# A change to a kernel

A Trainium2 kernel in Tile for eight cores. Each change is traced through the code before it is run; then its result is given, and at the end why.

## The inputs

From the reference program:

~~~python
D_MODEL = 1024
BATCH = 1
SEQ = 256
DEPTH = 2
N_META = 16
EPS = 1e-6
MASK_VALUE = -1e30
SWA_HEADS = 8
SWA_KV_HEADS = 2
SWA_HEAD_DIM = 64
SWA_WINDOW = 128
SWA_BLOCK = 128
MLA_HEADS = 8
MLA_Q_LORA = 384
MLA_KV_LORA = 256
MLA_NOPE_DIM = 64
MLA_ROPE_DIM = 32
MLA_V_DIM = 64
MLA_QUERY_BLOCK = 128
ROPE_THETA = 10000.0
ATTN_ALIGN = 128
ATTN_SPLITS = (SWA_HEADS * SWA_HEAD_DIM, SWA_KV_HEADS * SWA_HEAD_DIM, SWA_KV_HEADS * SWA_HEAD_DIM,
               MLA_Q_LORA, MLA_KV_LORA, MLA_ROPE_DIM)
ATTN_IN = sum(ATTN_SPLITS)
ATTN_MIX = SWA_HEADS * SWA_HEAD_DIM + MLA_HEADS * MLA_V_DIM
GLA_HEADS = 4
GLA_KEY_DIM = D_MODEL // 2
GLA_VALUE_DIM = D_MODEL
GLA_HEAD_K = GLA_KEY_DIM // GLA_HEADS
GLA_HEAD_V = GLA_VALUE_DIM // GLA_HEADS
GLA_GATE_RANK = 16
GLA_GATE_TAU = 16.0
GLA_CHUNK = 64
GLA_SPLITS = (GLA_KEY_DIM, GLA_KEY_DIM, GLA_VALUE_DIM, GLA_VALUE_DIM, GLA_GATE_RANK)
GLA_IN = sum(GLA_SPLITS)
PEER_N_KEYS = 128
PEER_EXPERTS = PEER_N_KEYS ** 2
~~~

The reference program's inputs, by name, type and shape, before any split over the cores:

~~~text
x: bfloat16 [1, 256, 1024]
meta_tokens: bfloat16 [16, 1024]
attn_norm: bfloat16 [1, 1024]
attn_w_in: bfloat16 [1, 1024, 1440]
mla_q_norm: bfloat16 [1, 384]
mla_w_uq: bfloat16 [1, 384, 768]
mla_kv_norm: bfloat16 [1, 256]
mla_w_ukv: bfloat16 [1, 256, 1024]
swa_sinks: bfloat16 [1, 8]
attn_w_out: bfloat16 [1, 1024, 1024]
gla_norm: bfloat16 [1, 1024]
gla_w_in: bfloat16 [1, 1024, 3088]
gla_w_gate: bfloat16 [1, 16, 512]
gla_b_gate: bfloat16 [1, 512]
gla_out_norm: bfloat16 [1, 256]
gla_w_out: bfloat16 [1, 1024, 1024]
ffn_norm: bfloat16 [2, 1024]
peer_w_query: bfloat16 [2, 1024, 1024]
peer_sub_keys: bfloat16 [2, 2, 128, 64]
peer_u: bfloat16 [2, 16384, 1024]
peer_v: bfloat16 [2, 16384, 1024]
final_norm: bfloat16 [1024]
~~~

## The kernel

This version passes the check below. Parts that the changes do not touch are left out, as marked.

~~~python
import ml_dtypes
import numpy as np
import concourse.bass as bass
from concourse import mybir
from concourse.kernels.custom_comms.mesh import tile_mesh_allgather_device, tile_mesh_alltoall_device
F32, BF, U32 = mybir.dt.float32, mybir.dt.bfloat16, mybir.dt.uint32
ACT = mybir.ActivationFunctionType
ALU = mybir.AluOpType
AX = mybir.AxisListType
G = [list(range(8))]
EPS = 1e-6
NEG = -1e30
_ALL = ("core_a", "core_b", "hbm")
def input_shard_spec():
    return {
# ... lines 16 to 24 left out
def _tables():
    pos = np.arange(272, dtype=np.float32)
    inv = (np.float32(10000.0) ** (-np.arange(0, 32, 2, dtype=np.float32) / np.float32(32))).astype(np.float32)
    ang = (pos[None, :] * inv[:, None]).astype(np.float32)
    c, s = np.cos(ang).astype(np.float32), np.sin(ang).astype(np.float32)
    cs = np.concatenate([c, c, -s, s], 0).astype(np.float32)
# ... lines 31 to 33 left out
    b = np.zeros((128, 1578), np.float32)
# ... lines 35 to 51 left out
def kernel(tc, ins, outs, dbg=None):
    nc = tc.nc
    V, S, P, GP = nc.vector, nc.scalar, nc.tensor, nc.gpsimd
# ... lines 55 to 58 left out
        if dbg is not None and name in dbg:
            GP.dma_start(out=dbg[name][tuple(slice(0, n) for n in ap.shape)], in_=ap)
    ET = mybir.EngineType
    with (tc.sbuf_pool(name="sb", bufs=1) as sb, tc.psum_pool(name="ps", bufs=1) as psp,
# ... lines 63 to 65 left out
        def enter(name):
            leave()
            cm = tc.tile_pool(name=name, bufs=1, reuse_waits="tile")
# ... lines 69 to 74 left out
        PERS = {"tb", "gst0", "gst", "gv0", "gv", "identf", "iot", "ones", "onef", "epst", "wi", "wg_b", "wgf", "hT0", "h1", "h3",
                "p0h2", "p1h2", "p0xa", "glxa", "p1xa", "ue"}
        def t(shape, dt, name, tag=None, bufs=None):
            kw = {"tag": tag or name}
            if bufs:
                kw["bufs"] = bufs
            pool = sb if name in PERS or name.startswith(("un", "skr", "skT", "wq", "uT", "vt", "wout")) else cur[0]
            return pool.tile(shape, dt, name=name, **kw)
        def ps(shape, name, tag="mm", bufs=3, dt=F32):
            return psp.tile(shape, dt, name=name, tag=tag, bufs=bufs)
# ... lines 85 to 88 left out
        xt0 = t([128, 1024], BF, "xt0")
# ... lines 90 to 93 left out
        v2 = lambda ap: ap.rearrange("(a b) -> a b", b=128)
        win = ins["attn_w_in"][0].rearrange("(a p) c -> p a c", p=128)
        w3 = t([128, 8, 768], BF, "wout_a", tag="wout")[:]
        xT = t([128, 8, 272], BF, "xT")
        w12 = t([128, 8, 192], BF, "w12")
        S.dma_start(out=tb[:, 0:402], in_=tb_d[:, 0:402])
        nc.sync.dma_start(out=xo[0:32, :], in_=ins["x"][0, bass.ds(pid * 32, 32), :])
        nc.sync.dma_start(out=xo[32:34, :], in_=ins["meta_tokens"][bass.ds(pid * 2, 2), :])
        S.dma_start(out=gst0[:], in_=v2(ins["attn_norm"][0]))
        for d in (0, 4):
            S.dma_start(out=w3[:, d:d + 4, 0:672], in_=win[:, d:d + 4, 768:1440])
        S.dma_start(out=xm[:], in_=ins["meta_tokens"][:, :])
        nc.sync.dma_start(out=xt0[:], in_=ins["x"][0, 0:128, :])
        nc.sync.dma_start(out=xt1[:], in_=ins["x"][0, 128:256, :])
        nc.sync.dma_start(out=w12[:, :, 0:64], in_=win[:, :, bass.ds(pid * 64, 64)])
        nc.sync.dma_start(out=w12[:, :, 64:128], in_=win[:, :, bass.ds(pid // 4 * 64 + 512, 64)])
        nc.sync.dma_start(out=w12[:, :, 128:192], in_=win[:, :, bass.ds(pid // 4 * 64 + 640, 64)])
        gst = t([47, 128], BF, "gst")
        row = 0
        def grow(ap, n):
            nonlocal row
            GP.dma_start(out=gst[row:row + n, :], in_=ap)
            row += n
            return row - n
        g_qn = grow(v2(ins["mla_q_norm"][0]), 3)
        g_kn = grow(v2(ins["mla_kv_norm"][0]), 2)
        g_f0 = grow(v2(ins["ffn_norm"][0]), 8)
        g_gl = grow(v2(ins["gla_norm"][0]), 8)
        g_f1 = grow(v2(ins["ffn_norm"][1]), 8)
        g_fi = grow(v2(ins["final_norm"][:]), 8)
        g_on = grow(v2(ins["gla_out_norm"][0]), 1)
        g_bg = grow(v2(ins["gla_b_gate"][0]), 1)
        NG = row
        cso = t([64, 34], F32, "cso")
        nc.sync.dma_start(out=cso[:, 0:32], in_=cs_d[:, bass.ds(pid * 32 + 16, 32)])
        nc.sync.dma_start(out=cso[:, 32:34], in_=cs_d[:, bass.ds(pid * 2, 2)])
        sk_raw = [t([128, 2, 64], BF, f"skr{l}") for l in range(2)]
        nc.sync.dma_start(out=tb[:, 402:], in_=tb_d[:, 402:])
        uq = t([128, 3, 128], BF, "uq")
        nc.sync.dma_start(out=uq[:, :, 0:96], in_=ins["mla_w_uq"][0].rearrange("(a p) c -> p a c", p=128))
        ukv = t([128, 2, 128], BF, "ukv")
        nc.sync.dma_start(out=ukv[:], in_=ins["mla_w_ukv"][0].rearrange("(a p) c -> p a c", p=128))
# ... lines 136 to 138 left out
        nc.sync.dma_start(out=sink[:], in_=ins["swa_sinks"][0:1, 0:1].to_broadcast([128, 1]))
        idb = tb[:, 0:128]
        ones = t([128, 128], BF, "ones")
        V.memset(ones[:], 1.0)
        onef = t([128, 128], F32, "onef")
        V.memset(onef[:], 1.0)
        epst = t([128, 1], F32, "epst")
        V.memset(epst[:], EPS)
        identf = t([128, 128], F32, "identf")
        V.tensor_copy(identf[:], idb)
        iot = t([128, 128, 16], BF, "iot")
        V.memset(w3[:, :, 704:768], 0.0)
        def after(x, y):
            tc.add_manual_dep(x.ins, y.ins.name, mybir.DependencyInfo(mybir.DependencyClass.Sync, mybir.DependencyReason.DATA), reason="load pacing")
# ... lines 153 to 161 left out
        def load_rows(L, dst, src, step, i0=0, i1=None):
# ... lines 163 to 173 left out
        class Flip:
# ... lines 175 to 186 left out
            def turn(self):
                if self.i == 16:
                    return
                i = self.i
                self.i += 1
                src = self.ue[:, i] if i < self.ne else self.un[i]
                pp = self.pp[i] = ps([128, 8, 128], f"up{self.l}_{i}", tag="tr", bufs=2, dt=BF)
                for d in range(8):
                    P.transpose(pp[:, d, :], src[:, d * 128:(d + 1) * 128], idb)
            def take(self, eng="H"):
                if self.k == self.i:
                    return
                i = self.k
                self.k += 1
                pp = self.pp.pop(i)
                if eng == "H":
                    eng = "VA"[i % 2]
                if eng == "A":
                    S.copy(self.uT[:, i], pp[:])
                else:
                    V.tensor_copy(self.uT[:, i], pp[:])
            def step(self, n=1, eng="H"):
                for _ in range(n):
                    self.turn()
                    self.take(eng)
        def drain(g):
            for _ in g:
                pass
        bc = lambda ap, n: ap.unsqueeze(2).to_broadcast([128, ap.shape[1], n])
        r8 = lambda ap: ap.rearrange("p (r t) -> p r t", r=8)
        KT = ((0, 16), (16, 128), (144, 128))
# ... lines 218 to 221 left out
        def fill(n):
            for _ in range(n):
                P.matmul(warm[:, 0:384], ones[:], tb[:, 0:384], start=True, stop=True)
# ... lines 225 to 244 left out
        lsend = t([128, 7, 2, 34], BF, "lsend")
        GP.memset(lsend[:, 5], 0.0)
        vp = t([128, 2, 3, 128], F32, "vp")
        GP.memset(vp[:], 0.0)
        def flip_x(j):
            c0, n = KT[j]
            pp = ps([128, 8, 128], f"xp{j}", tag="tr", bufs=2, dt=BF)
            for d in range(8):
                P.transpose(pp[:, d, 0:n], XS[j][:, d * 128:(d + 1) * 128], idb[0:n, 0:n])
            return xT[:, :, c0:c0 + n], pp[:, :, 0:n]
        lp = ps([128, 6, 34], "lp", tag="acc", bufs=2)
        for d0 in (0, 4):
            V.tensor_copy(w3[:, d0:d0 + 4, 672:688], w3[:, d0:d0 + 4, 656:672])
            V.tensor_copy(w3[:, d0:d0 + 4, 688:704], w3[:, d0:d0 + 4, 640:656])
            for i in (0, 1, 2, 3, 4, 5):
                for part in (xoh, xol):
                    if i == 0 and d0 == 0 and part is xol:
                        fill(3)
                    for d in range(d0, d0 + 4):
                        P.matmul(lp[:, i, :], w3[:, d, i * 128:(i + 1) * 128], part[:, d, :],
                                 start=d == 0 and i == 0 and part is xoh, stop=d == 7 and i == 5 and part is xol, skip_group_check=True)
            if d0 == 0:
                mop = ps([128, 34], "mop")
                P.matmul(mop[:], onef[:], sdo[:], start=True, stop=True)
                fill(1)
                mo = t([128, 34], F32, "mo")
                V.tensor_scalar(mo[:], mop[:], 1.0 / 1024, EPS, ALU.mult, ALU.add)
                eo = t([128, 34], F32, "eo")
                V.tensor_scalar(eo[:], mo[:], EPS, None, ALU.mult)
                lmo = t([128, 34], F32, "lmo")
                S.activation(lmo[:], mo[:], ACT.Ln)
                rxo = t([128, 34], F32, "rxo")
                S.activation(rxo[:], lmo[:], ACT.Exp, scale=-0.5)
                S.copy(lsend[:, 6].rearrange("p a t -> p (a t)").bitcast(F32), rxo[:])
        gvp = ps([128, 48], "gvp", dt=BF)
        P.transpose(gvp[:, 0:NG], gst[0:NG, :], idb[0:NG, 0:NG])
        lsq = t([128, 5, 34], F32, "lsq")
        S.activation(lsq[:], lp[:, 0:5, :], ACT.Square)
        wh = t([128, 8, 192], BF, "wh")
        wl = t([128, 8, 192], BF, "wl")
        def whi(d):
            S.activation(wh[:, d, :], w12[:, d, :], ACT.Copy, scale=gv0[:, d:d + 1])
        def wlo(d):
            return V.scalar_tensor_tensor(wl[:, d, :], w12[:, d, :], gv0[:, d:d + 1], wh[:, d, :], ALU.mult, ALU.subtract)
        for d in range(3):
            whi(d)
        gv = t([128, 48], F32, "gv")
        V.tensor_copy(gv[:, 0:NG], gvp[:, 0:NG])
        ka_ = t([64, 34], F32, "kra")
        V.tensor_tensor(ka_[:], lp[0:64, 5, :], rxo[0:64, :], ALU.mult)
        lsd = t([128, 2, 34], F32, "lsd")
        V.tensor_reduce(lsd[:, 0, :], lsq[:, 0:3].rearrange("p d t -> p t d"), AX.X, ALU.add)
        V.tensor_tensor(lsd[:, 1, :], lsq[:, 3, :], lsq[:, 4, :], ALU.add)
        kb_ = t([64, 34], F32, "krb")
        V.tensor_tensor(kb_[:], ka_[:], cso[:], ALU.mult)
        lg = t([128, 5, 34], F32, "lg")
        V.tensor_tensor(lg[:], lp[:, 0:5, :], bc(gv[:, g_qn:g_qn + 5], 34), ALU.mult)
        x1 = flip_x(1)
        x2 = flip_x(2)
        lsp = ps([128, 2, 34], "lsp")
        P.matmul(lsp[:], onef[:], lsd[:], start=True, stop=True)
        kc_ = t([32, 34], F32, "krc")
        V.tensor_tensor(kc_[:], kb_[0:32, :], kb_[32:64, :], ALU.add)
# ... lines 308 to 312 left out
        S.activation(lln[:], lf[:], ACT.Ln)
        lr = t([128, 2, 34], F32, "lr")
        S.activation(lr[:], lln[:], ACT.Exp, scale=-0.5)
        V.tensor_copy(lsend[0:32, 5, 0, :], kc_[:])
        V.tensor_copy(x1[0][:, 4:8], x1[1][:, 4:8])
        x0 = flip_x(0)
        fill(10)
        V.tensor_copy(x2[0], x2[1])
        V.tensor_tensor(lsend[0:32, 5, 1, :], kc_[:], lsend[0:32, 5, 0, :], ALU.subtract)
        lx = t([128, 5, 34], F32, "lx")
        V.tensor_tensor(lx[:, 0:3], lg[:, 0:3], lr[:, 0:1, :].to_broadcast([128, 3, 34]), ALU.mult)
        V.tensor_tensor(lx[:, 3:5], lg[:, 3:5], lr[:, 1:2, :].to_broadcast([128, 2, 34]), ALU.mult)
        V.tensor_copy(lsend[:, 0:5, 0, :], lx[:])
        V.tensor_tensor(lsend[:, 0:5, 1, :], lx[:], lsend[:, 0:5, 0, :], ALU.subtract)
        lrx = t([128, 8, 7, 2, 34], BF, "lrx")
        tile_mesh_allgather_device(tc, lrx[:].rearrange("p r a b t -> p r (a b t)"), lsend[:].rearrange("p a b t -> p (a b t)"),
                                   "R p f -> S p R f", replica_groups=G)
        GP.iota(iot[:], pattern=[[1, 128], [0, 16]], base=0, channel_multiplier=0, allow_small_or_imprecise_dtypes=True)
        V.tensor_copy(*x0)
        fl0 = Flip(0)
        L0 = Loads(None, 2)
        fl0.load(L0, 0, 4)
        for d in range(3, 8):
            whi(d)
        p1 = ps([128, 272], "p1")
        for d in range(8):
            wi_ = wlo(d)
            if d == 0:
                L0.q = [wi_] * 3
            P.matmul(p1[:], wh[:, d, 0:128], xT[:, d, :], start=d == 0, stop=False)
            P.matmul(p1[:], wl[:, d, 0:128], xT[:, d, :], start=False, stop=d == 7)
            if d in (1, 3, 5, 7):
                fl0.step(1, "A")
        wout = t([128, 8, 1024], BF, "wout0", tag="wout")
        wsrc = ins["attn_w_out"][0].rearrange("(b h p) n -> b p h n", b=2, p=64)
        fl0.load(L0, 4, 10)
        for l in range(2):
            L0.go(sk_raw[l][:], ins["peer_sub_keys"][l].rearrange("a n k -> n a k"))
        for b in range(2):
            for c in (0, 4):
                L0.go(wout[b * 64:b * 64 + 64, c:c + 4], wsrc[b, :, c:c + 4, :])
        wq0 = t([128, 8, 1024], BF, "wq0", tag="wq")
        for c in range(0, 8, 2):
            L0.go(wq0[:, c:c + 2], ins["peer_w_query"][0][c * 128:(c + 2) * 128, :].rearrange("(a p) c -> p a c", p=128))
        fl0.load(L0, 10, 16)
        wi = t([128, 8, 528], BF, "wi")
        wg_b = t([16, 128], BF, "wg_b")
        gwin = ins["gla_w_in"][0].rearrange("(a p) c -> p a c", p=128)
        L0.go(wi[:, :, 512:528], gwin[:, :, 3072:3088])
        L0.go(wg_b[:], ins["gla_w_gate"][0])
        L0.go(wi[:, :, 0:128], gwin[:, :, bass.ds(pid // 2 * 128, 128)])
        L0.go(wi[:, :, 128:256], gwin[:, :, bass.ds(pid // 2 * 128 + 512, 128)])
        V.tensor_copy(uq[:, :, 96:112], uq[:, :, 80:96])
        V.tensor_copy(uq[:, :, 112:128], uq[:, :, 64:80])
        def window_values(j):
            c0, n = KT[j]
            pv = ps([128, 64], f"pv{j}", tag="tr", bufs=2)
            for d in range(8):
                P.matmul(pv[:], xT[:, d, c0:c0 + 128], wh[:, d, 128:192], start=d == 0, stop=False)
                P.matmul(pv[:], xT[:, d, c0:c0 + 128], wl[:, d, 128:192], start=False, stop=d == 7)
            (V.tensor_copy if j else S.copy)(vp[0:n, 0, j, 0:64], pv[0:n, :])
        fill(2)
# ... lines 375 to 379 left out
        class Head:
# ... lines 381 to 386 left out
            def scores(self, qi):
# ... lines 388 to 390 left out
                sp = self.sp[qi] = ps([128, 272], f"s{qi}{self.a}")
# ... lines 392 to 397 left out
            def exps(self, qi):
                a, sp, mxv = self.a, self.sp[qi], self.mxv[qi]
# ... lines 400 to 430 left out
                tp = ps([128, 3, 128], f"pt{qi}{a}", tag="tr", bufs=2)
# ... lines 432 to 443 left out
                    self.osp = ps([128, 272], f"osp{self.a}", tag="acc", bufs=2)
# ... lines 445 to 448 left out
            def out(self):
                hs = slice(self.a * 64, self.a * 64 + 64)
# ... lines 451 to 456 left out
        def up(w, i0, n, name):
            pp = ps([128, 272], name, tag="acc", bufs=2)
# ... lines 459 to 478 left out
        V.tensor_tensor(kaT[:], p1[64:128, :], rx[64:128, :], ALU.mult)
        S.copy(kbT[0:64, :], pk[0:64, :])
        S.activation(qbT[0:64, :], pq[0:64, :], ACT.Copy, scale=96 ** -0.5)
        hd0 = Head(0, qaT, kaT)
        hd1 = Head(1, qbT, kbT)
        fill(2)
        hd0.scores(1)
        hd0.scores(2)
        V.scalar_tensor_tensor(qr[64:128, :], pq[64:128, :], 96 ** -0.5, cs[64:128, :], ALU.mult, ALU.mult)
        hd0.most(1)
        V.tensor_tensor(qbT[64:96, :], qr[64:96, :], qr[96:128, :], ALU.add)
# ... lines 490 to 492 left out
        S.copy(vT[64:128, :], pk[64:128, :])
        fill(2)
# ... lines 495 to 501 left out
        hd1.scores(2)
        hd1.exps(1)
        f1 = hd0.flip(1)
        fill(1)
        hd1.most(2)
        hd0.weights(2)
        hd1.exps(2)
        hd1.scores(0)
        fill(6)
        f2 = hd0.flip(2)
        fill(2)
        hd1.most(0)
        hd0.weights(0)
        hd1.exps(0)
        f0 = hd0.flip(0)
        window_values(1)
        hd1.weights(1)
        window_values(2)
        hd1.weights(2)
        fill(2)
        for j, (c0, n) in enumerate(KT):
            pv = ps([128, 64], f"pvb{j}", tag="mm")
            P.transpose(pv[0:n, :], vT[64:128, c0:c0 + n], identf[64:128, 64:128])
            S.copy(vp[0:n, 1, j, 64:128], pv[0:n, :])
        g1 = hd1.flip(1)
        hd0.values(1, *f1)
        g2 = hd1.flip(2)
        hd0.values(2, *f2)
        hd1.weights(0)
        hd0.values(0, *f0)
        g0 = hd1.flip(0)
        fill(5)
        hd1.values(1, *g1)
        hd0.out()
        hd1.values(2, *g2)
        hd1.values(0, *g0)
        hd1.out()
        fill(2)
        orx = t([128, 8, 2, 34], BF, "orx")
        tile_mesh_alltoall_device(tc, orx[:].rearrange("p r a t -> p r (a t)"), osend[:].rearrange("p r a t -> p r (a t)"), replica_groups=G)
        skT = []
        for l in range(2):
            pp = ps([128, 128], f"skp{l}", dt=BF)
            P.transpose(pp[:], sk_raw[l][:].rearrange("p a k -> p (a k)"), idb)
            st = t([128, 256], F32, f"skT{l}")
            GP.memset(st[:], 0.0)
            S.copy(st[0:64, 0:128], pp[0:64, :])
            S.copy(st[64:128, 128:256], pp[64:128, :])
            skT.append(st)
        fl0.step(3, "H")
        fill(1)
        fl0.step(1, "H")
        h1 = t([128, 8, 34], F32, "h1")
        for dh in range(2):
            hp = ps([128, 4, 2, 34], f"h1p{dh}", tag="acc", bufs=2)
# ... lines 557 to 560 left out
            V.tensor_tensor(ht[:], hT[:, dh * 4:dh * 4 + 4], hp[:, :, 0, :], ALU.add)
            V.tensor_tensor(h1[:, dh * 4:dh * 4 + 4], ht[:], hp[:, :, 1, :], ALU.add)
        fl0.turn()
        fl0.turn()
        D("h1", h1[:])
        def norm(h, g0, name, nt, low=None, t0=0, tag=None):
            def tt(shape, dt, name_):
                return t(shape, dt, name_, tag=tag and tag + name_[len(name):])
            sq = tt([128, 8, nt], F32, name + "sq")
            S.activation(sq[:], h[:, :, t0:t0 + nt], ACT.Square)
            hg = tt([128, 8, nt], F32, name + "hg")
            V.tensor_tensor(hg[:], h[:, :, t0:t0 + nt], bc(gv[:, g0:g0 + 8], nt), ALU.mult)
            sd = tt([128, nt], F32, name + "sd")
            V.tensor_reduce(sd[:], sq[:].rearrange("p d t -> p t d"), AX.X, ALU.add)
            qh = ql = None
            if low is not None:
                qh = tt([128, 8, nt], BF, name + "qh")
                S.copy(qh[:], hg[:])
                if low:
                    ql = tt([128, 8, nt], BF, name + "ql")
                    V.tensor_tensor(ql[:], hg[:], qh[:], ALU.subtract)
            sp = ps([128, nt], name + "sp")
            P.matmul(sp[:], onef[:], sd[:], start=True, stop=True)
            ln = tt([128, nt], F32, name + "ln")
            S.activation(ln[:], sp[:], ACT.Ln, bias=epst[:], scale=1.0 / 1024)
            r = tt([128, nt], F32, name + "r")
            S.activation(r[:], ln[:], ACT.Exp, scale=-0.5)
# ... lines 588 to 596 stand in the diff
                self.gi = gi
                self.l, self.k, self.q, self.t0, self.n, self.R, self.mcol, self.scol = l, f"p{l}g{gi}", q, t0, n, R, mcol, scol
            def tk(self, shape, dt, name, bufs=2):
                return t(shape, dt, self.k + name, tag="tk" + name, bufs=bufs)
            def first(self, s):
                R = self.R
                vals, ix, rep = self.tk([128, 2, 16], F32, "v"), self.tk([128, 3, 16], U32, "ix"), self.tk([128, 256], F32, "rep")
# ... lines 604 to 606 left out
                for step in range(5):
                    for p in range(2):
                        sp, rp, lo, hi = sps[p], rps[p], vals[0:R, p, 0:8], vals[0:R, p, 8:16]
                        if step == 0:
                            V.max(lo, sp)
                        elif step == 1:
                            V.match_replace(rp, lo, sp, -3e38)
                        elif step == 2:
                            V.max(hi, rp)
                        elif step == 3:
                            V.max_index(ix[0:R, p, 0:8], lo, sp)
                        else:
                            V.max_index(ix[0:R, p, 8:16], hi, rp)
                        yield
                self.idr = self.tk([128, 2, 16, 16], BF, "idr")
                S.copy(self.idr[0:R], ix[0:R, 0:2, :].unsqueeze(3).to_broadcast([R, 2, 16, 16]))
            def second(self):
# ... lines 624 to 645 left out
                eq, em, X = self.tk([128, 2, 16, 16], BF, "eq", 1), self.tk([128, 2, 16, 16], BF, "em", 1), self.tk([128, 2, 16], BF, "X")
# ... lines 647 to 699 left out
                    wp = ps([128, 4, 128], f"{self.k}wp{c}", tag="tr", bufs=2)
# ... lines 701 to 718 left out
            def down(self, vt, d0, d1, w0=0, w1=None):
                w1 = w1 or self.w
                for d in range(d0, d1, 2):
                    yp = ps([128, 2, w1 - w0], f"{self.k}yp{w0}_{d}", tag="acc", bufs=2)
# ... lines 723 to 738 left out
            def total(self, h, h2):
                n, t0 = self.w // 8, self.t0
                sp = ps([128, 8, n], self.k + "sum")
                for rr in range(8):
                    P.matmul(sp[:], idb, self.yr[:, rr], start=rr == 0, stop=rr == 7)
                return V.tensor_tensor(h2[:, :, t0:t0 + n], h[:, :, t0:t0 + n], sp[:], ALU.add)
        def peer(l, h, nt, wq, fl, g0, late, after_v, fin=None):
            nm = f"p{l}"
            qh, ql, r, hi = norm(h, g0, nm + "n", nt, low=l == 0)
            xa = gather(hi, nm, nt)
            while fl.k < fl.i:
                fl.take()
            S.preload_act_table_set("gelu_apprx_tanh_and_others")
            parts = [qh, ql] if l == 0 else [qh]
            M0 = nt == 34
            ld = []
            vt = Tiles(f"v{l}", ins["peer_v"][l])
            qp = ps([128, 8, nt], nm + "qp", tag="acc", bufs=2)
            for hh in range(8):
                k = 0
                for d in range(8):
                    for part in parts:
                        mm = P.matmul(qp[:, hh, :], wq[:, d, hh * 128:(hh + 1) * 128], part[:, d, :], start=k == 0, stop=k == 8 * len(parts) - 1)
                        k += 1
                if M0 and hh == 3:
                    ld.append(Loads(mm))
                    vt.load(ld[0], 0, fl.i // 2 * 2)
            groups = [(0, 16, 128, 146, 128), (16, 16, 128, 146, 128)]
            if nt == 34:
                groups.append((32, 2, 16, 274, 144))
            rt = []
            for gi, (t0, n, R, mcol, scol) in enumerate(groups):
                q = t([128, 8, n], F32, f"{nm}q{gi}")
                V.tensor_tensor(q[:], qp[:, :, t0:t0 + n], r[:, t0:t0 + n].unsqueeze(1).to_broadcast([128, 8, n]), ALU.mult)
# ... lines 773 to 778 stand in the diff
            ga = t([128, 16, 8, nt], BF, nm + "ga")
            clock = [0.0, 1.0]
            vn = [2 * len(vt.buf)]
            def acts():
                for i in range(16):
                    ap_ = ps([128, 8, nt], f"{nm}ac{i}")
                    for d in range(8):
                        mm = P.matmul(ap_[:], fl.uT[:, i, d, :], xa[:, :, d, :], start=d == 0, stop=d == 7)
                    S.activation(ga[:, i], ap_[:], ACT.Gelu_apprx_tanh)
                    more = fl.i < 16
                    fl.step(1, "A")
                    clock[1] += 0.5 * more
                    if not ld:
                        ld.append(Loads(mm))
                    L = ld[0]
                    nv = fl.i // 2 * 2
                    if nv > vn[0]:
                        vt.load(L, vn[0], nv)
                        vn[0] = nv
                    yield
# ... lines 799 to 805 stand in the diff
                for _ in main:
                    clock[0] += cost
                    for g in list(live):
                        if next(g, live) is live:
                            live.remove(g)
                        else:
                            clock[0] += cost
                    while clock[1] <= clock[0]:
                        if next(act, None) is None:
                            pass
                        clock[1] += 1.11
                for g in live:
                    run(g)
            run(A.first(sab[:, 0, :]))
            run(A.second(), B.first(sab[:, 1, :]))
            if M:
                run(M.first(sm_), cost=0.02)
            run(A.spread(), cost=1.45 if M else 1.3)
            am = A.matrix()
            for _ in range(2):
                next(am)
                next(am)
                next(act, None)
# ... lines 829 to 835 stand in the diff
            bs = B.spread()
            next(bs)
            drain(act)
            A.weigh(ga, 8)
            drain(bs)
            av = A.down(vt, 0, 8)
            bm = B.matrix()
            for _ in range(3):
                next(av)
            next(bm)
            next(bm)
            next(av)
            drain(bm)
            h2 = t([128, 8, nt], F32, nm + "h2")
            if M:
                drain(M.second())
                next(av)
                next(av)
                next(av)
                ms = M.spread()
                next(ms)
                drain(av)
                drain(ms)
                drain(M.matrix())
                A.send()
            else:
                drain(av)
                A.send()
            S.preload_act_table_set("natural_log_exp_and_others")
            B.weigh(ga, 0)
# ... lines 866 to 877 stand in the diff
            if M:
                M.weigh(ga, 0)
                M.weigh(ga, 8)
# ... lines 881 to 901 stand in the diff
        nxt = {}
        def late0(L):
            nxt["fl"] = Flip(1, 8)
            L.go(wi[:, :, 256:384], gwin[:, :, bass.ds(pid * 128 + 1024, 128)])
            L.go(wi[:, :, 384:512], gwin[:, :, bass.ds(pid * 128 + 2048, 128)])
            nxt["fl"].early(L, 0, 2)
        def late1(gate):
            L = Loads(gate)
            nxt["fl"].early(L, 2, 8)
            nxt["wout"] = t([128, 8, 1024], BF, "wout1", tag="wout")
            nxt["wq"] = t([128, 8, 1024], BF, "wq1", tag="wq")
            load_rows(L, nxt["wout"], ins["gla_w_out"][0], 2)
            load_rows(L, nxt["wq"], ins["peer_w_query"][1], 2)
# ... lines 915 to 945 stand in the diff
        az = t([128, 272], F32, "az")
        S.activation(az[:], zp[:], ACT.Abs, bias=bg)
        ez = t([128, 272], F32, "ez")
        S.activation(ez[:], az[:], ACT.Exp, scale=-1.0)
        lz = t([128, 272], F32, "lz")
        S.activation(lz[:], ez[:], ACT.Ln, bias=1.0)
        mz = t([128, 272], F32, "mz")
        V.tensor_scalar(mz[:], zp[:], bg, 0.0, ALU.add, ALU.min)
        fl1.turn()
        fl1.turn()
        fl1.take("V")
        fl1.take("A")
        la = t([128, 272], F32, "la")
# ... lines 959 to 966 stand in the diff
        d1 = t([128, 272], F32, "d1")
        S.activation(d2[:], bcu[:], ACT.Exp, scale=-1.0 / 16)
        S.activation(d1[:], bcu[:], ACT.Exp, scale=1.0 / 16)
        S.copy(r8(vTb[:, 16:272]), vpp[:, :, 0:32])
        S.copy(r8(vTb[:, 0:16]), vpp[:, :, 32:34])
        kdb = t([128, 272], BF, "kdb")
        V.tensor_tensor(r8(kdb[:, 16:272]), kp[:, :, 0:32], r8(d2[:, 16:272]), ALU.mult)
# ... lines 974 to 980 stand in the diff
        S.activation(er[:], rc[:], ACT.Exp, scale=-1.0)
        l1 = t([128, 256], F32, "l1")
# ... lines 983 to 1003 stand in the diff
        V.scalar_tensor_tensor(r8(rg[:]), rp[:, :, 0:32], gv[:, g_on:g_on + 1], r8(sg[:]), ALU.mult, ALU.mult)
        fill(2)
        up_ = ps([128, 4, 128], "gup")
        for n, (c0, m) in enumerate(CH[:4]):
# ... lines 1008 to 1017 stand in the diff
        fill(3)
        op_ = ps([128, 256], "gop", tag="tr", bufs=2)
        for n in range(4):
            P.matmul(op_[:, n * 64:n * 64 + 64], vch[:, n + 1, :], atm[:, n, :], start=n == 0, stop=False, skip_group_check=True)
        for n in range(4):
            fill(1)
            P.matmul(op_[:, n * 64:n * 64 + 64], sbf[:, n, :], qd[:, n * 64:n * 64 + 64], start=False, stop=n == 3, skip_group_check=True)
        osq = t([128, 256], BF, "osq")
        S.activation(osq[:], op_[:], ACT.Square)
        gsd = t([128, 8, 96], BF, "gsd")
# ... lines 1028 to 1043 stand in the diff
        ro = t([128, 4, 32], F32, "ro")
        S.activation(ro[:], rol[:], ACT.Exp, scale=-0.5)
# ... lines 1046 to 1052 stand in the diff
                P.matmul(h3p[:, d, :], wout1[:, s, d * 128:(d + 1) * 128], on[:, s, :], start=s == 0, stop=s == 7)
        h3 = t([128, 8, 32], F32, "h3")
        V.tensor_tensor(h3[:], h2[:, :, 0:32], h3p[:], ALU.add)
        fl1.turn()
        fl1.turn()
        D("h3", h3[:])
# ... lines 1059 to 1072 stand in the diff
        peer(1, h3, 32, nxt["wq"], fl1, g_f1, (lambda L: None,) * 2, lambda: None, finish)
        leave()
~~~

## The check

Each version is built for the chip and then run in the instruction-level simulator with its race detector on. The run must end, and the outputs must be finite and agree with the reference within bounds. A version can fail by a data race, a semaphore race, a deadlock, NaN or inf, wrong values, a read of memory that it has not written, or a refusal by the build. The simulator fills memory that was never written with NaN and refuses most reads of bytes that still belong to an earlier tile. Tile gives a tile its slot at its first write; tiles of one tag take their slots in the order in which the code first writes them, while other ready work may be reordered; a deadlock over slots is found when the kernel is built.

## Change 1, to the kernel above

~~~diff
--- before.py
+++ after.py
@@ -588,9 +588,10 @@
             hi = tt([128, 8, nt], BF, name + "hi")
             V.tensor_tensor(hi[:], hg[:], r[:].unsqueeze(1).to_broadcast([128, 8, nt]), ALU.mult)
             return qh, ql, r, hi
-        def gather(hi, name, nt):
-            xa = t([128, 8, 8, nt], BF, name + "xa", tag="xa", bufs=2)
-            tile_mesh_allgather_device(tc, xa[:].rearrange("p r a t -> p r (a t)"), hi[:].rearrange("p a t -> p (a t)"), "R p f -> S p R f", replica_groups=G)
+        def gather(hi, name, nt, xa=None):
+            if xa is None:
+                xa = t([128, 8, 8, nt], BF, name + "xa", tag="xa", bufs=2)[:]
+            tile_mesh_allgather_device(tc, xa.rearrange("p r a t -> p r (a t)"), hi[:].rearrange("p a t -> p (a t)"), "R p f -> S p R f", replica_groups=G)
             return xa
         class Route:
             def __init__(self, l, gi, q, t0, n, R, mcol, scol):
@@ -773,6 +774,7 @@
                 rt.append(Route(l, gi, q[:].rearrange("p a b -> p (a b)"), t0, n, R, mcol, scol))
             A, B = rt[0], rt[1]
             M = rt[2] if nt == 34 else None
+            fl.turn()
             sab = ps([128, 2, 256], nm + "sab", tag="acc", bufs=2)
             P.matmul(sab[:, 0, :], A.q, skT[l][:], start=True, stop=True)
             P.matmul(sab[:, 1, :], B.q, skT[l][:], start=True, stop=True)
@@ -799,7 +801,8 @@
             if M:
                 sm_ = ps([128, 256], nm + "sm", tag="acc", bufs=2)
                 P.matmul(sm_[0:16, :], M.q, skT[l][:], start=True, stop=True)
-            fl.step(2, "A")
+            fl.take("A")
+            fl.step(1, "A")
             act = acts()
             def run(main, *others, cost=0.25):
                 live = list(others)
@@ -829,7 +832,7 @@
                 clock[1] += 1.7
             drain(am)
             late[0](ld[0])
-            run(B.second(), cost=0.3)
+            run(B.second(), cost=0.3 if M else 0.34)
             A.room()
             B.room(M)
             late[1](A.weigh(ga, 0))
@@ -866,12 +869,13 @@
             B.weigh(ga, 8)
             bn = 8 * B.n
             bv = B.down(vt, 0, 4, 0, bn)
-            if fin:
+            if not M:
                 next(bv)
                 next(bv)
                 next(bv)
                 A.total(h, h2)
                 f0 = fin(0, h2)
+                next(f0)
                 next(bv)
                 next(f0)
             drain(bv)
@@ -881,21 +885,24 @@
                 drain(B.down(vt, 0, 4, bn))
             bv = B.down(vt, 4, 8)
             next(bv)
-            if not fin:
+            if M:
                 next(bv)
-            if fin:
+                A.total(h, h2)
+                f0 = fin(0, h2)
+                next(bv)
+                next(f0)
+            else:
                 drain(f0)
-            else:
-                A.total(h, h2)
             drain(bv)
             B.send()
+            drain(f0)
             nf = after_v()
             if nf:
                 nf.step(2)
                 fill(4)
             B.total(h, h2)
             fill(5)
-            if fin:
+            if not M:
                 drain(fin(1, h2))
             return h2
         wgf = t([16, 128], F32, "wgf")
@@ -915,31 +922,45 @@
         def after_v0():
             return nxt["fl"]
         enter("peer0")
-        h2 = peer(0, h1, 34, wq0, fl0, g_f0, (late0, late1), after_v0)
+        gxt = t([128, 2176], BF, "glxa", tag="xa", bufs=2)
+        gxa = [gxt[:, 0:1024].rearrange("p (r a t) -> p r a t", r=8, a=8), gxt[:, 1024:2176].rearrange("p (r a t) -> p r a t", r=8, a=8)]
+        def first_half(g, h):
+            _, _, _, hi = norm(h, g_gl, "gna", 16, tag="p0n")
+            yield
+            yield
+            gather(hi, "gla", 16, gxa[0])
+        h2 = peer(0, h1, 34, wq0, fl0, g_f0, (late0, late1), after_v0, first_half)
         D("h2", h2[:])
         enter("gla")
         wout1 = nxt["wout"]
-        _, _, _, hi = norm(h2, g_gl, "gn", 34)
-        xa = gather(hi, "gl", 34)
+        _, _, _, hi = norm(h2, g_gl, "gn", 18, t0=16)
+        gather(hi, "gl", 18, gxa[1])
         V.tensor_copy(wgf[:], wg_b[:])
         rst = t([128, 272], F32, "rst")
         V.tensor_copy(rst[:], tb[:, 402:674])
         fl1 = nxt["fl"]
-        fl1.step(2)
-        fill(3)
-        fl1.step(2)
-        def gproj(c0, n, name, tag="mm"):
+        fl1.turn()
+        fl1.turn()
+        fl1.take("A")
+        fl1.take("V")
+        gps = {}
+        for name, c0, n, tag in (("ggp", 512, 16, "mm"), ("gqp", 0, 128, "mm"), ("gkp", 128, 128, "mm"), ("gvp", 256, 128, "acc"), ("grp", 384, 128, "acc")):
             pp = ps([128, 8, 34], name, tag=tag, bufs=3 if tag == "mm" else 2)
             for d in range(8):
-                mm = P.matmul(pp[0:n], wi[:, d, c0:c0 + n], xa[:, :, d, :], start=d == 0, stop=d == 7)
+                P.matmul(pp[0:n, :, 0:16], wi[:, d, c0:c0 + n], gxa[0][:, :, d, :], start=d == 0, stop=False, skip_group_check=True)
+            gps[name] = (pp, c0, n)
+        def gproj(name):
+            pp, c0, n = gps[name]
+            for d in range(8):
+                mm = P.matmul(pp[0:n, :, 16:34], wi[:, d, c0:c0 + n], gxa[1][:, :, d, :], start=False, stop=d == 7, skip_group_check=True)
             return pp, mm
-        gp_, gmm = gproj(512, 16, "ggp")
+        gp_, gmm = gproj("ggp")
         L1 = Loads(gmm)
         fl1.load(L1, 8, 16)
         g1 = t([16, 272], F32, "g1")
         V.tensor_copy(r8(g1[:, 16:272]), gp_[0:16, :, 0:32])
         S.copy(r8(g1[:, 0:16]), gp_[0:16, :, 32:34])
-        qp, _ = gproj(0, 128, "gqp")
+        qp, _ = gproj("gqp")
         zp = ps([128, 272], "gzp")
         P.matmul(zp[:], wgf[:], g1[:], start=True, stop=True)
         bg = gv[:, g_bg:g_bg + 1]
@@ -959,8 +980,8 @@
         V.tensor_tensor(la[:], mz[:], lz[:], ALU.subtract)
         bcu = t([128, 272], F32, "bcu")
         V.tensor_tensor_scan(bcu[:], rst[:], la[:], 0.0, ALU.mult, ALU.add)
-        kp, _ = gproj(128, 128, "gkp")
-        vpp, _ = gproj(256, 128, "gvp", "acc")
+        kp, _ = gproj("gkp")
+        vpp, _ = gproj("gvp")
         CH = ((0, 16), (16, 64), (80, 64), (144, 64), (208, 64))
         vTb = t([128, 272], BF, "vTb")
         d2 = t([128, 272], F32, "d2")
@@ -974,7 +995,21 @@
         V.tensor_tensor(r8(kdb[:, 0:16]), kp[:, :, 32:34], r8(d2[:, 0:16]), ALU.mult)
         qd = t([128, 256], BF, "qd")
         V.scalar_tensor_tensor(r8(qd[:]), qp[:, :, 0:32], 128 ** -0.5, r8(d1[:, 16:272]), ALU.mult, ALU.mult)
-        rp, _ = gproj(384, 128, "grp", "acc")
+        ktp = ps([64, 4, 128], "ktp", tag="tr", bufs=2, dt=BF)
+        CT = (0, 16, 80, 144, 208)
+        for n, c0 in enumerate(CT[:4]):
+            P.transpose(ktp[:, n, :], kdb[:, c0:c0 + 64], idb)
+        vch = t([64, 5, 128], BF, "vch")
+        vtp = ps([64, 5, 128], "gvtp", tag="tr", bufs=2, dt=BF)
+        for n, c0 in enumerate(CT):
+            P.transpose(vtp[:, n, :], vTb[:, c0:c0 + 64], idb)
+        atp = ps([64, 4, 64], "atp")
+        for n in range(4):
+            P.matmul(atp[:, n, :], kdb[:, 16 + n * 64:80 + n * 64], qd[:, n * 64:n * 64 + 64], start=True, stop=True)
+        keT = t([64, 4, 128], BF, "keT")
+        V.tensor_copy(keT[:], ktp[:])
+        S.copy(vch[:], vtp[:])
+        rp, _ = gproj("grp")
         rc = t([128, 256], F32, "rc")
         V.tensor_scalar(r8(rc[:]), rp[:, :, 0:32], -80.0, None, ALU.max)
         er = t([128, 256], F32, "er")
@@ -983,21 +1018,6 @@
         S.activation(l1[:], er[:], ACT.Ln, bias=1.0)
         sg = t([128, 256], F32, "sg")
         S.activation(sg[:], l1[:], ACT.Exp, scale=-1.0)
-        ktp = ps([64, 4, 128], "ktp", tag="tr", bufs=2, dt=BF)
-        for n, (c0, m) in enumerate(CH[:4]):
-            P.transpose(ktp[0:m, n, :], kdb[:, c0:c0 + m], idb)
-        vch = t([64, 5, 128], BF, "vch")
-        vtp = ps([64, 5, 128], "gvtp", tag="tr", bufs=2, dt=BF)
-        for n, (c0, m) in enumerate(CH):
-            P.transpose(vtp[0:m, n, :], vTb[:, c0:c0 + m], idb)
-        atp = ps([64, 4, 64], "atp")
-        for n in range(4):
-            P.matmul(atp[:, n, :], kdb[:, 16 + n * 64:80 + n * 64], qd[:, n * 64:n * 64 + 64], start=True, stop=True)
-        keT = t([64, 4, 128], BF, "keT")
-        V.tensor_copy(keT[0:16, 0, :], ktp[0:16, 0, :])
-        V.tensor_copy(keT[:, 1:4, :], ktp[:, 1:4, :])
-        S.copy(vch[0:16, 0, :], vtp[0:16, 0, :])
-        S.copy(vch[:, 1:5, :], vtp[:, 1:5, :])
         atm = t([64, 4, 64], BF, "atm")
         V.tensor_tensor(atm[:], atp[:], tb[0:64, 674:738].unsqueeze(1).to_broadcast([64, 4, 64]), ALU.mult)
         rg = t([128, 256], F32, "rg")
@@ -1008,10 +1028,11 @@
             P.matmul(up_[:, n, :], keT[0:m, n, :], vch[0:m, n, :], start=True, stop=True)
         sf = t([128, 4, 128], F32, "sf")
         sbf = t([128, 4, 128], BF, "sbf")
-        V.tensor_copy(sf[:, 0, :], up_[:, 0, :])
         for n in range(4):
             c0, m = CH[n]
             dec = d1[:, c0 + m - 1:c0 + m]
+            if n == 0:
+                V.tensor_copy(sf[:, 0, :], up_[:, 0, :])
             S.activation(sbf[:, n, :], sf[:, n, :], ACT.Copy, scale=dec)
             if n < 3:
                 V.scalar_tensor_tensor(sf[:, n + 1, :], sf[:, n, :], dec, up_[:, n + 1, :], ALU.mult, ALU.add)
@@ -1028,16 +1049,14 @@
         V.tensor_tensor(gsd[:, :, 0:32], r8(op_[:]), r8(rg[:]), ALU.mult)
         ssp = ps([128, 256], "gssp")
         P.matmul(ssp[:], ones[:], osq[:], start=True, stop=True)
-        S.copy(gsd[:, :, 32:64], r8(ssp[:]))
-        V.tensor_tensor(gsd[:, :, 64:96], r8(ssp[:]), gsd[:, :, 32:64], ALU.subtract)
+        S.copy(gsd[:, :, 32:96].bitcast(F32), r8(ssp[:]))
         grx = t([128, 8, 96], BF, "grx")
         tile_mesh_alltoall_device(tc, grx[:], gsd[:], replica_groups=G)
         fl1.step(2)
-        fill(5)
-        sa = t([128, 8, 32], F32, "sa")
-        V.tensor_tensor(sa[:], grx[:, :, 32:64], grx[:, :, 64:96], ALU.add)
+        fl1.turn()
+        fl1.turn()
         sb2 = t([128, 4, 32], F32, "sb2")
-        sav = sa[:].rearrange("p (h f) t -> p h f t", f=2)
+        sav = grx[:, :, 32:96].bitcast(F32).rearrange("p (h f) t -> p h f t", f=2)
         V.tensor_tensor(sb2[:], sav[:, :, 0, :], sav[:, :, 1, :], ALU.add)
         rol = t([128, 4, 32], F32, "rol")
         S.activation(rol[:], sb2[:], ACT.Ln, bias=epst[:], scale=1.0 / 256)
@@ -1046,7 +1065,9 @@
         on = t([128, 8, 32], BF, "on")
         V.tensor_tensor(on[:].rearrange("p (h f) t -> p h f t", f=2), grx[:, :, 0:32].rearrange("p (h f) t -> p h f t", f=2),
                         ro[:].unsqueeze(2).to_broadcast([128, 4, 2, 32]), ALU.mult)
-        fill(6)
+        fl1.take("A")
+        fl1.take("V")
+        fill(3)
         h3p = ps([128, 8, 32], "h3p", tag="acc", bufs=2)
         for d in range(8):
             for s in range(8):
@@ -1059,14 +1080,26 @@
         enter("peer1")
         def finish(g, h):
             nm = f"fn{g}"
-            _, _, _, yb = norm(h, g_fi, nm, 16, t0=g * 16, tag="fn")
+            tt = lambda shape, dt, name: t(shape, dt, nm + name, tag="fn" + name)
+            hs = h[:, :, g * 16:g * 16 + 16]
+            hg, sq, sd = tt([128, 8, 16], F32, "hg"), tt([128, 8, 16], F32, "sq"), tt([128, 16], F32, "sd")
+            V.tensor_tensor(hg[:], hs, bc(gv[:, g_fi:g_fi + 8], 16), ALU.mult)
+            S.activation(sq[:], hs, ACT.Square)
+            V.tensor_reduce(sd[:], sq[:].rearrange("p d t -> p t d"), AX.X, ALU.add)
             yield
-            yp = [ps([16, 4, 128], f"{nm}yp{i}", dt=BF) for i in range(2)]
+            yp = [ps([16, 4, 128], f"{nm}yp{i}") for i in range(2)]
             for d in range(8):
-                P.transpose(yp[d // 4][:, d % 4, :], yb[:, d, :], idb)
-            yo = t([16, 8, 128], BF, nm + "yo", tag="fnyo")
-            V.tensor_copy(yo[:, 0:4], yp[0][:])
-            S.copy(yo[:, 4:8], yp[1][:])
+                if d == 4:
+                    sp = ps([16, 1], nm + "sp", tag="tr", bufs=2)
+                    P.matmul(sp[:], sd[:], onef[:, 0:1], start=True, stop=True)
+                P.transpose(yp[d // 4][:, d % 4, :], hg[:, d, :], identf[:])
+            ln, r = tt([16, 1], F32, "ln"), tt([16, 1], F32, "r")
+            S.activation(ln[:], sp[:], ACT.Ln, bias=epst[0:16], scale=1.0 / 1024)
+            S.activation(r[:], ln[:], ACT.Exp, scale=-0.5)
+            yo = tt([16, 8, 128], BF, "yo")
+            V.tensor_scalar(yo[:, 0:4], yp[0][:], r[:], None, ALU.mult)
+            S.activation(yo[:, 4:8], yp[1][:], ACT.Copy, scale=r[:])
+            yield
             yall = t([128, 8, 1024], BF, ("wout_y", "wq_y")[g], tag=("wout", "wq")[g])[0:16]
             tile_mesh_allgather_device(tc, yall, yo[:].rearrange("p a b -> p (a b)"), "R p f -> S p R f", replica_groups=G)
             nc.sync.dma_start(out=outs[0][0].rearrange("(r g p) f -> g p r f", g=2, p=16)[g], in_=yall)
~~~

### Trace

1. The diff, hunk by hunk.
 - `gather` gains a destination AP argument.
 - In `peer`, `fl.step(2)` becomes an early `fl.turn()`, then `take` and `step(1)` (tag `tr`).
 - The cost of `B.second()` becomes 0.34 for layer 1.
 - `fin` now also runs in layer 0, as `first_half`, with norm tags `p0n*`.
 - `gxt` (tag `xa`, 2176 columns) is cut at 1024.
 - Five projection tiles are filled in two column ranges, 0:16 and 16:34 (three in `mm`, two in `acc`).
 - The order of the Flip calls in gla changes.
 - The `ktp`/`vtp`/`atp` block moves before `grp` and uses 64-wide chunks `CT`.
 - The `sf` copy moves into the loop.
 - `gsd`/`grx` columns 32:96 carry F32 by bitcast.
 - `finish` transposes F32 `hg` and scales afterwards.

2. `gather` returns an AP, either `t(...)[:]` or the argument. The reader `xa[:, :, d, :]` in `acts` indexes an AP of the same four dimensions. Sizes: `gxt[:, 0:1024]` is 8·8·16 and `gxt[:, 1024:2176]` is 1152 = 8·8·18. The sources `hi` are 8·16 = 128 and 8·18 = 144 per partition, so each `f` matches. The ranges do not overlap.

3. Does calling `tile()` for `glxa` before `p0xa` upset the two `xa` slots? Slots go at first write: `p0xa` (gather in `peer`), then `glxa` (gather in `first_half`), then `p1xa`. The third needs the slot of `p0xa`, whose last readers are the `acts` matmuls, all emitted by `drain(act)` in layer 0. All three names are in `PERS`, so `gxt` outlives the peer0 pool. No cycle.

4. Generator trips, layer 0. `bv = B.down(vt, 4, 8)` is advanced three times and then drained. In layer 1 the passing code advanced `down(vt, 0, 4)`, also two passes of the loop, four times, so three cannot exhaust it. `A.total` writes `h2[:, :, 0:16]` (w//8 = 16, t0 = 0), and `first_half` reads exactly `0:16` through `norm(h, g_gl, "gna", 16, ...)`. `next(f0)` stops at the first yield, and `drain(f0)` after `B.send()` runs to the gather. In layer 1, `next(f0)` comes twice, `drain(f0)` does the allgather, and the second `drain(f0)` meets an exhausted generator, which is harmless. `f0` is bound on both branches.

5. Are tags `p0nsq`, `p0nhg`, `p0nsd`, `p0nln`, `p0nr`, `p0nhi` (one slot each) free for `gna`? The readers of the peer norm's tiles under these tags are in `norm` itself, the `q` products with `r`, and the gather of `hi`. All are emitted long before `first_half`. The new tiles are smaller (16 against 34 columns). `low=None` leaves `qh`/`ql` alone. Closed.

6. The second half: `norm(h2, g_gl, "gn", 18, t0=16)` covers columns 16..33. These come from `B.total`, where B holds 16 tokens and M its two; it precedes the return of `h2`. Every column has one writer before its read.

7. PSUM for the split projections. Each tile is 8·34·4 = 1088 bytes, one bank. The first pass writes `pp[0:n, :, 0:16]` with `start=d == 0`; the second writes `pp[0:n, :, 16:34]` with `start=False` throughout. Does the second add to stale data? The Trainium skill's PSUM page says a first matmul clears the written-bits of the whole 2 KiB bank over the quadrants written, and a later matmul without the flag overwrites where the bit is clear. Bits are set only on the addressed columns of a strided output. So 16:34 have clear bits, `d == 0` overwrites and `d` = 1..7 add. For `ggp`, n = 16 touches quadrant 0 in both passes. No other group opens in those banks between.

8. Slots for that block. `mm` has 3: `ggp`, `gqp`, `gkp` fill them after `gnsp` is read. The next `mm` is `gzp`, written after `gproj("ggp")` and the two copies to `g1`, which free `ggp`. Then `atp` takes `gzp`'s slot, freed by `az` and `mz`, and both are emitted before `atp`. `gup` takes `gkp`'s, freed by the `kdb` products; `gssp` takes `gqp`'s, freed by `qd`. `acc`: `gvp` and `grp` hold both until `vTb` and `rc`/`rg` read them; the next user is `h3p`, later. A deadlock here would need a taker ahead of a reader, and none is.

9. `tr` slots. In `peer`, one turn is held across `sab`, which is `acc`; `take("A")` follows, then `step(1)`. In gla: turn, turn, take, take; the same again after `mz`; then `ktp`, `vtp`; then `gop`, after both were copied; then `step(2)`, turn, turn, take, take; then two turns taken at the top of `peer`. Never three held. Turns in gla: 2+2+2+2+2 = 10, as before (4+2+2+2). With `nf.step(2)` that makes 12, then 14 before `acts` and 16 within. Index 8 is first turned after `fl1.load(L1, 8, 16)`; the lower ones use `ue`, loaded by `early`.

10. Cost 0.34: does `A.weigh(ga, 0)` still find its `ga`? A larger cost advances `clock[0]` faster, so at least as many `acts` trips precede it. Layer 0 is unchanged.

11. The 64-wide chunks: `CT` ends at 208+64 = 272, the width of `vTb`. `ktp` and `vtp` (1024 and 1280 bytes) are written on all 64 rows, so the whole-tile copies read no unwritten bytes. The rows 16..63 of chunk 0 hold tokens of the next chunk; `keT[0:m, n, :]` and `vch[0:m, n, :]` with m = 16 keep them out of the sum, and `vch[:, n + 1, :]` starts at chunk 1. `kdb` and `vTb` are fully written above. `sf[:, 0, :]` is still copied before its first reader.

12. Bitcast: `gsd[:, :, 32:96]` starts 64 bytes into a 192-byte row, both multiples of 4, giving `[128, 8, 32]` F32, the shape of `r8(ssp[:])`. The exchange moves BF to BF without a cast, so bytes survive. `sav` views `grx` the same way. Could halves resembling bf16 NaN be flagged? The only later readers of 32:96 use the F32 view. Whether the builder's bitcast takes a strided 3-D AP is not printed; the shape divides evenly, so nothing printed refuses it.

13. `finish`: `hg` F32 goes through `P.transpose` with `identf[:]` into F32 PSUM, `[16, 4, 128]` = 2048 bytes, exactly a bank; dtypes agree, as the PSUM page requires for a transpose. `sp` `[16, 1]` = `sd`ᵀ·ones, the sum per token on the token's partition, matching `r[:]` as a `[16, 1]` scalar. `epst[0:16]` is written at the start. `sp` sits in `tr`, with no `tr` tile pending. Each VectorE and ScalarE instruction has one PSUM tensor input. Scaling after the transpose gives h·g·r, the same value. `fn*` tags are reused by `finish(1)` after `f0` is drained.

14. Weighing: space hardly grows; `sa` disappears. The riskiest new access is the second-range matmul accumulating into a bank whose group was opened on other columns; `start=d == 0` on the first range clears the whole bank, which closes it. What remains is the strided bitcast and the unseen bodies of the collective helpers. No fault followed from the printed lines, so the forecast is a pass.

Verdict before the run: it passes the check (chance of passing: 79 in 100).

### Result

The version produced NaN or inf.

~~~text
concourse.bass_interp.WorkerFailure: Worker process crashed during simulation: 2 (exit code 1), 4 (exit code 1), 7 (exit code 1)
Worker 2 raised bass_rust.NonfiniteError: gsd_2348 has 128 nan elements, 1.0416666666666665%
(The other workers' errors are in this exception's `raised`, and on stderr.)
~~~

## Trying a fix

Worker 2 reports 128 NaN in `gsd`, 1.0417 percent, so the read covers 12288 = 128·96 elements: one destination's block, with likely one NaN per partition. Change 1 stores `ssp` as F32 through `gsd[:, :, 32:96].bitcast(F32)`, but the all-to-all still reads `gsd[:]` as BF. The low half of a finite F32 can have all eight bf16 exponent bits set. `ones` makes a token's sum equal on every partition, so one such sum gives 128. Step 12 raised this but counted only the F32 readers, forgetting the exchange. A repair must read those bytes as F32. Viewing both exchange operands so keeps the full sums; a bf16 pair in 0:32 takes its exponent from the finite high half. `lsend[:, 6]` has the same slip and passed by its values.

~~~diff
--- before.py
+++ after.py
@@ -326,5 +326,5 @@
         V.tensor_tensor(lsend[:, 0:5, 1, :], lx[:], lsend[:, 0:5, 0, :], ALU.subtract)
         lrx = t([128, 8, 7, 2, 34], BF, "lrx")
-        tile_mesh_allgather_device(tc, lrx[:].rearrange("p r a b t -> p r (a b t)"), lsend[:].rearrange("p a b t -> p (a b t)"),
+        tile_mesh_allgather_device(tc, lrx[:].rearrange("p r a b t -> p r (a b t)").bitcast(F32), lsend[:].rearrange("p a b t -> p (a b t)").bitcast(F32),
                                    "R p f -> S p R f", replica_groups=G)
         GP.iota(iot[:], pattern=[[1, 128], [0, 16]], base=0, channel_multiplier=0, allow_small_or_imprecise_dtypes=True)
@@ -1052,5 +1052,5 @@
         S.copy(gsd[:, :, 32:96].bitcast(F32), r8(ssp[:]))
         grx = t([128, 8, 96], BF, "grx")
-        tile_mesh_alltoall_device(tc, grx[:], gsd[:], replica_groups=G)
+        tile_mesh_alltoall_device(tc, grx[:].bitcast(F32), gsd[:].bitcast(F32), replica_groups=G)
         fl1.step(2)
         fl1.turn()
~~~

The exchanges move the same bytes, now as 48 and 238 F32 words per block. Real F32 values are read as such, and pairs of finite bf16 values form finite words, so no NaN should appear. All offsets are even in bf16 elements. The new risk is that an unseen helper expects BF operands. A fault later in the gla block or in `finish` could have been hidden, though the trace found none, so a pass remains likely. Chance of passing: 83 in 100.

The patched version passed the check.

The pass confirms that, with both exchanges viewed as F32, no check objects. It only quiets the check: the same bytes travel as before, viewed as F32, and no overlap or part of the change is given up (not run on a chip). "A repair must read those bytes as F32" is too strong, since the removed BF pair would also do. No run tested the `lsend` hunk alone, and "passed by its values" is likely, not shown.

## Why change 1 failed

The deciding rule comes from the message and the passing run: finiteness is judged by the dtype of the view that an access uses, since `gsd` stayed a BF tile and only the exchange's views changed. Before the change the sums travelled as a BF value and its BF remainder, each an ordinary finite number.

On a chip only the checker objects: the BF-to-BF exchange does no arithmetic, and `sav` reads the bytes back as F32 (not run).

The trace in hindsight. Step 12 went wrong. It asked "Could halves resembling bf16 NaN be flagged?" and answered "The only later readers of 32:96 use the F32 view." That is false: the exchange itself reads all 96 columns as BF, and step 12 had noted that "The exchange moves BF to BF". It took a byte-preserving move to be exempt from a finiteness test, although the check names no such exemption.

The odds could be counted beforehand: 256 sums per core, each low half with about 1 chance in 256 of an all-ones exponent if its bits are arbitrary. Step 12 did not ask why the removed pair, with its remainder in `gsd[:, :, 64:96]`, was there.

Step 14 listed "the strided bitcast" as remaining, but step 12 had raised it as a doubt about what the builder accepts, not about values. The builder took it, in the failing version and in the patched version. Its "No fault followed from the printed lines" rested on step 12's answer and falls with it.

To carry over. When a change stores fp32 bits in a bf16 tile through a bitcast, list every reader that takes the tile as bf16, collectives included, and estimate how often a low half has an all-ones exponent.
